# A change to a kernel

A Trainium2 kernel in Tile. Each change is traced through the code before it is run; then its result is given, and at the end why.

## The inputs

From the reference program:

~~~python
D_MODEL = 1024
BATCH = 1
SEQ = 2048
DEPTH = 1
DEC_BATCH = 8
DEC_SEQ = 16
PAST_LEN = 256
CHUNK = 64
MIX_WIDTH = D_MODEL
HG_WIDTH = MIX_WIDTH // 2
HG_HEAD_DIM = 128
HG_HEADS = HG_WIDTH // HG_HEAD_DIM
ATT_WIDTH = MIX_WIDTH - HG_WIDTH
ATT_HEAD_DIM = 64
ATT_HEADS = ATT_WIDTH // ATT_HEAD_DIM
LEFT_CHUNKS = 8
ATT_REACH = LEFT_CHUNKS * CHUNK
BAND = ATT_REACH + CHUNK
REL_CLIP = 128
N_REL = 2 * REL_CLIP + 1
D_FF = 4 * D_MODEL
IN_WIDTH = 4 * HG_WIDTH + 3 * ATT_WIDTH
SPLITS = [HG_WIDTH, 2 * HG_WIDTH, 3 * HG_WIDTH, 4 * HG_WIDTH,
          4 * HG_WIDTH + ATT_WIDTH, 4 * HG_WIDTH + 2 * ATT_WIDTH]
EPS = 1e-6
NEG = -1e30
kernel_name = 'hymba_hgrn2_chunkband_stream_step'
_drawn_inputs = setup_inputs
def setup_inputs(seed: int = 0) -> dict:
    key = jax.random.key(seed)
    ks = jax.random.split(key, 16)
    n = lambda k, shape, s: (jax.random.normal(k, shape, jnp.float32) * s)
    att_cache_len = min(ATT_REACH, PAST_LEN)
    return {
        'x_prompt': n(ks[0], (BATCH, SEQ, D_MODEL), 1.0),
        'x_sample': n(ks[1], (DEC_BATCH, DEC_SEQ, D_MODEL), 1.0),
        'state_hgrn': n(ks[2], (DEPTH, DEC_BATCH, HG_HEADS, HG_HEAD_DIM, HG_HEAD_DIM), 0.5),
        'cache_k': n(ks[3], (DEPTH, DEC_BATCH, att_cache_len, ATT_HEADS, ATT_HEAD_DIM), 1.0),
        'cache_v': n(ks[4], (DEPTH, DEC_BATCH, att_cache_len, ATT_HEADS, ATT_HEAD_DIM), 1.0),
        'lb_param': n(ks[5], (DEPTH, HG_WIDTH), 0.5),
        'norm1_g': 1.0 + n(ks[6], (DEPTH, D_MODEL), 0.1),
        'w_in': n(ks[7], (DEPTH, D_MODEL, IN_WIDTH), D_MODEL ** -0.5),
        'hg_norm_g': 1.0 + n(ks[8], (DEPTH, HG_WIDTH), 0.1),
        'rel_bias': n(ks[9], (DEPTH, ATT_HEADS, N_REL), 0.5),
        'att_norm_g': 1.0 + n(ks[10], (DEPTH, ATT_WIDTH), 0.1),
        'w_out': n(ks[11], (DEPTH, MIX_WIDTH, D_MODEL), MIX_WIDTH ** -0.5),
        'norm2_g': 1.0 + n(ks[12], (DEPTH, D_MODEL), 0.1),
        'w_up': n(ks[13], (DEPTH, D_MODEL, D_FF), D_MODEL ** -0.5),
        'w_down': n(ks[14], (DEPTH, D_FF, D_MODEL), 0.5 * D_FF ** -0.5),
        'final_norm_g': 1.0 + n(ks[15], (D_MODEL,), 0.1),
    }
def setup_inputs(seed=0):
    import zlib
    import numpy as np
    out = dict(_drawn_inputs(seed))
    spreads = {}
    factors = {}
    for name, (base, spread) in spreads.items():
        noise = np.random.default_rng([zlib.crc32(name.encode()), seed]).standard_normal(out[name].shape)
        drawn = base * np.exp(spread * noise) if base else spread * noise
        out[name] = __import__('jax').numpy.asarray(drawn.astype(out[name].dtype))
    for name, factor in factors.items():
        out[name] = (out[name] * factor).astype(out[name].dtype)
    return out
~~~

## The kernel

This version passes the check below. Parts that the changes do not touch are left out, as marked.

~~~python
from contextlib import ExitStack
import concourse.bass as bass
import concourse.tile as tile
from concourse import mybir
from concourse.masks import make_identity
from concourse._compat import with_exitstack
F32 = mybir.dt.float32
F32R = mybir.dt.float32r
BF16 = mybir.dt.bfloat16
U8 = mybir.dt.uint8
AF = mybir.ActivationFunctionType
ALU = mybir.AluOpType
PSUM = bass.MemoryType.PSUM
DRAM = bass.MemoryType.DRAM
P = 128
D = 1024
KT = D // P
NPT = 16
NTT = 17
HGH = 4
AH = 8
DFF = 4096
EPS = 1e-6
# ... lines 24 to 30 stand in the diff
TODO.append(("o", range(12, 14)))
NV = 10
HN = KT * P * max(len(x) for x in GROUPS_M)
def splits(n):
    k = -(-n // 512)
    s = n // k
    return [(i * s, s) for i in range(k)]
LAG1, LAG = 18.0, 36.0
class Ctx:
    pass
def consts(c, pool):
    nc = c.nc
    c.ident = pool.tile([P, P], F32, name="ident")
    make_identity(nc, c.ident)
    c.ones = pool.tile([P, P], F32, name="ones")
    nc.gpsimd.memset(c.ones, 1.0)
    c.r1 = pool.tile([P, NTT], F32, name="r1")
# ... lines 48 to 50 left out
def gain_tile(c, pool, name, a):
    n = a.shape[-1]
    t = pool.tile([P, n], F32, name=name)
    c.nc.sync.dma_start(out=t, in_=a.broadcast_to([P, n]))
    return t
def gain_rows(c, t, a, ps_pool, tag):
# ... lines 57 to 59 left out
    def spread():
        for o in range(0, n, 512):
            ps = ps_pool.tile([P, 512], F32, tag=tag, name="grow_ps")
            nc.tensor.matmul(ps, c.ones[0:1, :], t[0:1, o:o + 512], start=True, stop=True)
            nc.scalar.copy(t[:, o:o + 512], ps)
    return spread
def rsq(c, ss, n, width, key="", r=None):
    nc = c.nc
    if r is None:
        r = c.small.tile([P, 8], F32, tag="r" + key, name="r", bufs=4)
    nc.gpsimd.tensor_scalar(out=r[:, :n], in0=ss, scalar1=1.0 / width, scalar2=EPS,
                            op0=ALU.mult, op1=ALU.add)
    nc.gpsimd.tensor_tensor(out=r[:, :n], in0=r[:, :n], in1=c.mhalf[:, :n], op=ALU.pow)
    return r
def sumsq(c, x, n, key=""):
    nc = c.nc
    junk = c.junk.tile([P, n], BF16, tag="junk" + key.replace("y", ""), name="junk")
    ss = c.small.tile([P, 1], F32, tag="ss" + key, name="ss", bufs=4)
    nc.scalar.activation(junk[:, :n], x, AF.Square, accum_out=ss)
    return ss
def rows(c, prompt, sample, t):
    return prompt[t * P:(t + 1) * P, :] if t < NPT else sample
def transpose_split(c, src, hi, lo, col, nk=KT):
    nc = c.nc
    for k0 in range(0, nk, 4):
        ps = c.ps_tx.tile([P, 4, P], F32, tag=c.ps_tx_tag, name="tx")
        for k in range(4):
            nc.tensor.transpose(ps[:, k, :], src[:, (k0 + k) * P:(k0 + k + 1) * P], c.ident)
        h = hi[:, k0:k0 + 4, col:col + P]
        nc.scalar.copy(h, ps)
        nc.vector.tensor_tensor(out=lo[:, k0:k0 + 4, col:col + P], in0=ps, in1=h.bitcast(F32),
                                op=ALU.subtract)
def norm_rows(c, x, g, out, key=""):
    r = rsq(c, sumsq(c, x, D, key), 1, D, key)
    c.nc.vector.scalar_tensor_tensor(out=out, in0=x, scalar=r[:, 0:1], in1=g,
                                     op0=ALU.mult, op1=ALU.mult)
def weave(a, na, b, nb):
    done = [0.0, 0.0]
    live = [True, True]
    turn = None
    idle = 0
    while any(live):
        i = turn if turn is not None else int(done[0] * nb > done[1] * na)
        turn = None
        if not live[i]:
            i = 1 - i
        try:
            w = next((a, b)[i])
        except StopIteration:
            live[i] = False
            continue
        if w is None:
            turn = 1 - i
            idle += 1
            if idle > 1 or not live[1 - i]:
                yield None
                idle = 0
        else:
            done[i] += w
            idle = 0
            yield w
def run(gen):
    for w in gen:
        assert w is not None
class HT:
    def __init__(self, c, tiles):
        self.c, self.tiles, self.next, self.ld = c, tiles, 0, []
        self.hi, self.lo = c.hT
    def ready(self):
        return True
    def pre(self, n=1):
        while n and len(self.ld) < len(self.tiles) and self.ready():
            self.ld.append(self.load(self.tiles[len(self.ld)]))
            n -= 1
    def add(self):
        j = self.next
        if j == len(self.tiles) or not self.ready():
            return
        self.next += 1
        self.pre(j + 1 - len(self.ld))
        self.put(self.ld[j], slice(j * P, (j + 1) * P))
        self.pre()
    def load(self, t):
        c, nc = self.c, self.c.nc
        first = t not in c.r1_known
        if first:
            token_scale(c, t, c.xfirst[t])
        xT = c.xin.tile([P, D], F32, tag="x", name="xT")
        nc.sync.dma_start(out=xT, in_=c.xT[t])
        xT = xT.rearrange("p (k t) -> p k t", k=KT)
        eng = nc.vector if first and t != NPT else nc.gpsimd
        eng.tensor_tensor(out=xT, in0=xT, in1=c.g1[:, :, None].broadcast_to([P, KT, P]), op=ALU.mult)
        rb = c.small.tile([P, P], F32, tag="rb", name="rb", bufs=3)
        nc.scalar.activation(rb, c.ones, AF.Copy, scale=c.r1[:, t:t + 1])
        return xT, rb
    def put(self, x, col):
        c, nc = self.c, self.c.nc
        xT, rb = x
        ps = c.ps_tx.tile([P, 4, P], F32, tag=c.ps_tx_tag, name="rT")[:, 0, :]
        nc.tensor.matmul(ps, rb, c.ident, start=True, stop=True)
        nc.vector.tensor_tensor(out=xT, in0=xT, in1=ps[:, None, :].broadcast_to([P, KT, P]), op=ALU.mult)
        h = self.hi[:, :, col]
        nc.scalar.copy(h, xT)
        nc.vector.tensor_tensor(out=self.lo[:, :, col], in0=xT, in1=h.bitcast(F32), op=ALU.subtract)
def token_scale(c, t, x):
    c.r1_known.add(t)
    rsq(c, sumsq(c, x, D), 1, D, r=c.r1[:, t:t + 1])
def token_scales(c, tiles):
    x = None
    for t in list(tiles) + [None]:
        if x is not None:
            token_scale(c, last, x)
        if t is not None:
            last, x = t, c.xst.tile([P, D], F32, tag="x", name="x")
            c.nc.scalar.dma_start(out=x, in_=rows(c, c.x_prompt, c.x_sample, t))
        yield
class OT(HT):
    def __init__(self, c, tiles, ready=lambda: True):
        super().__init__(c, tiles)
        self.ready = ready
    def load(self, t):
        c = self.c
        og = c.xin.tile([P, D], F32, tag="x", name="og")
        c.nc.sync.dma_start(out=og, in_=c.og[t * P:(t + 1) * P, :])
        return og
    def put(self, og, col):
        transpose_split(self.c, og, self.hi, self.lo, col.start)
def wpools(c, s, bufs, raws, xs):
    c.xin = s.enter_context(c.tc.tile_pool(reuse_waits="tile", name="xin", bufs=xs))
# ... lines 189 to 195 stand in the diff
        self.p = []
        self.kp = kp = PIECE // ncol
        for r0 in range(0, w.shape[1], RAW):
# ... lines 199 to 229 stand in the diff
    for i, (lh, ll, rh, rl) in enumerate(pairs):
        nc.tensor.matmul(ps, lh, rh, start=(i == 0), stop=False)
        nc.tensor.matmul(ps, lh, rl, start=False, stop=False)
        nc.tensor.matmul(ps, ll, rh, start=False, stop=(i == n - 1))
        if (i + 1) % (n // parts) == 0 and i + 1 < n:
            yield
PARTS = 2
Y1, Y2 = 1.7, 1.7
def proj_fm(c, w, hT, n, parts=PARTS):
    hi, lo = hT.hi, hT.lo
    for f in range(WC // P):
        fs = slice(f * P, (f + 1) * P)
        for c0, cn in splits(n):
            ps = c.ps_mm.tile([P, 512], F32, tag="mm", name="mm")[:, :cn]
            cs = slice(c0, c0 + cn)
            for _ in mm3(c, ps, [(w.hi(k, fs), w.lo(k, fs), hi[:, k, cs], lo[:, k, cs]) for k in range(KT)], parts):
                yield f, cs, None
            yield f, cs, ps
def proj_tm(c, w, hT, js, parts=PARTS):
    hi, lo = hT.hi, hT.lo
    full = slice(0, WC)
    for j in js:
        ts = slice(j * P, (j + 1) * P)
        ps = c.ps_mm.tile([P, 512], F32, tag="mm", name="mm")[:, :WC]
        for _ in mm3(c, ps, [(hi[:, k, ts], lo[:, k, ts], w.hi(k, full), w.lo(k, full)) for k in range(KT)], parts):
            yield j, None
        yield j, ps
def fm_cost(cs):
    return 0.01 * (cs.stop - cs.start) / PARTS
TM_COST = 2.6 / PARTS
def lower_bound(c, pool):
# ... lines 261 to 265 left out
    row = c.small.tile([P, P], F32, tag="rb", name="rb", bufs=3)[0:4, :]
    nc.sync.dma_start(out=row, in_=c.lb_param.rearrange("o (h p) -> (o h) p", p=P))
    ps = c.ps_tx.tile([P, 4, P], F32, tag=c.ps_tx_tag, name="lbT")[:, 0, :4]
    nc.tensor.transpose(ps, row, c.ident[0:4, 0:4])
# ... lines 270 to 272 left out
    nc.vector.tensor_tensor(out=a, in0=a, in1=mx, op=ALU.subtract)
    nc.scalar.activation(e, a, AF.Exp)
    nc.vector.reciprocal(a, e)
    nc.vector.tensor_tensor(out=e, in0=e, in1=a, op=ALU.mult)
    nc.vector.tensor_tensor(out=c.lb, in0=e, in1=e, op=ALU.subtract)
    nc.vector.tensor_scalar(out=c.lb1, in0=c.lb, scalar1=-1.0, scalar2=1.0, op0=ALU.mult, op1=ALU.add)
def hgrn_proj(c, gs, start):
    nc = c.nc
    hT = start
    GMAX = max(len(x) for x in GROUPS) * P
    flat = c.qf
    b = c.h0p.tile([P, HN], F32, tag="h_lo", name="bias")
    c.bias = b[:, :AH * 640].rearrange("p (h k) -> p h k", h=AH)
    c.oa = b[:, AH * 640:AH * 640 + D]
    for gi, g in enumerate(gs):
        tiles = GROUPS[gi]
        n = len(tiles) * P
        nxt = None
        g.v = [c.hv.tile([P, 512], F32, tag="v", name="v") for _ in tiles]
        def tok(w, dst, ch, sig, done, pre=None):
            for j in range(len(tiles)):
                if pre:
                    pre()
                for _, ps in proj_tm(c, w, hT, [j]):
                    if ps is None:
                        yield TM_COST
                        continue
                    d = dst[j][:, ch * WC:(ch + 1) * WC]
                    if sig:
                        sg = c.sig.tile([P, 512], F32, tag="sig", name="sig")[:, :WC]
                        nc.scalar.activation(sg, ps, AF.Sigmoid)
                        nc.gpsimd.tensor_tensor(out=sg, in0=sg, in1=c.hgain[:, ch * WC:(ch + 1) * WC], op=ALU.mult)
                        nc.vector.tensor_tensor(out=d, in0=ps, in1=sg, op=ALU.mult)
                    else:
                        nc.scalar.copy(d, ps)
                    yield TM_COST
                done.append(j)
        w = next(c.ws)
        yield from tok(w, g.v, 0, False, [], pre=hT.add)
        scales = token_scales(c, GROUPS[gi + 1] if gi + 1 < len(gs) else [])
        o = 4 * GMAX * (gi % 2)
        g.q, g.f = (flat[:, x:x + HGH * GMAX].rearrange("p (h n) -> p h n", h=HGH)[:, :, :n]
                    for x in (2 * o, 2 * o + HGH * GMAX))
        for ch in range(2):
            w = next(c.ws)
            for f, cs, ps in proj_fm(c, w, hT, n):
                if ps is None:
                    yield fm_cost(cs)
                    continue
                h = ch * 2 + f
                sg = c.sig.tile([P, 512], F32, tag="sig", name="sig")[:, :cs.stop - cs.start]
                nc.scalar.activation(sg, ps, AF.Sigmoid)
                nc.vector.tensor_scalar(out=g.f[:, h, cs], in0=sg, scalar1=c.lb1[:, h:h + 1],
                                        scalar2=c.lb[:, h:h + 1], op0=ALU.mult, op1=ALU.add)
                next(scales, None)
                yield fm_cost(cs)
        if 1 <= gi <= 4:
            att_bias(c, 2 * gi - 2, 2)
        for ch in range(2):
            w = next(c.ws)
            for f, cs, ps in proj_fm(c, w, hT, n):
                if ps is None:
                    yield fm_cost(cs)
                    continue
                nc.scalar.copy(g.q[:, ch * 2 + f, cs], ps)
                next(scales, None)
                yield fm_cost(cs)
        g.fq = True
        if not gi:
            c.hgain_put()
        w = next(c.ws)
        yield from tok(w, g.v, 1, False, [])
        g.gate = [c.hv.tile([P, 512], F32, tag="gate", name="gate") for _ in tiles]
        for ch in range(2):
            w = next(c.ws)
            if ch:
                nxt = HT(c, GROUPS[(gi + 1) % len(gs)])
            fin = []
            for cost in tok(w, g.gate, ch, True, fin):
                if nxt and len(fin) > nxt.next:
                    nxt.add()
# ... lines 354 to 356 left out
        hT = nxt
    yield from att_v(c, c.vt, GROUPS[0], hT)
    c.hT0 = hT
def hgrn_tile(c, g, j, t, seq):
    nc = c.nc
    sample = t == NPT
    ts = slice(j * P, (j + 1) * P)
    q, f = g.q[:, :, ts], g.f[:, :, ts]
    top = 16 if sample else P
# ... lines 366 to 369 left out
    nc.vector.tensor_tensor(out=qp, in0=q, in1=f, op=ALU.mult)
    nc.scalar.activation(ks, f, AF.Copy, bias=1.0, scale=-1.0)
    ps = c.ps_sc.tile([P, HGH, P], F32, tag=f"sc{seq % 2}", name="ps_sc")
    for h in range(HGH):
        nc.tensor.matmul(ps[:, h, :], ks[:, h, :], q[:, h, :], start=True, stop=True)
    nc.vector.tensor_tensor(out=sc, in0=ps, in1=c.ident[:, None, :].broadcast_to([P, HGH, P]), op=ALU.mult)
    tcur, B, off, lev = f, 1, 0, 0
    while B < top:
        n2 = P // (2 * B)
        ps = c.ps_sc.tile([P, HGH, P], F32, tag=f"sc{seq % 2}", name="ps_sc")
# ... lines 380 to 386 left out
        else:
            pc = ps.rearrange("p h t -> p (h t)")[:, :HGH * 64].rearrange("p (m b) -> p m b", b=B)
            up = qp.rearrange("p h (n two b) -> p h n two b", two=2, b=B)[:, :, :, 1, :]
# ... lines 390 to 414 left out
    ps = c.ps_st.tile([P, HGH, P], F32, tag="st", name="ps_kt")
# ... lines 416 to 419 left out
    po = c.ps_o.tile([P, HGH, P], F32, tag="o", name="ps_o")
    vv = v.rearrange("p (h d) -> p h d", h=HGH)
    if not sample:
        first = t == 0
# ... lines 424 to 427 left out
        pst = c.ps_st.tile([P, HGH, P], F32, tag="st", name="ps_st")
# ... lines 429 to 454 left out
                pst = c.ps_st.tile([P, HGH, P], F32, tag="st", name="ps_st")
# ... lines 456 to 475 left out
def phase_hgrn(c):
    tc, nc = c.tc, c.nc
    with ExitStack() as s:
        def pool(name, bufs, **k):
            return s.enter_context(tc.tile_pool(reuse_waits="tile", name=name, bufs=bufs, **k))
        cp = pool("h_const", 1)
# ... lines 482 to 487 left out
        c.ps_mm = pool("h_psmm", 2, space=PSUM)
        c.ps_tx, c.ps_tx_tag = pool("h_pstr", 2, space=PSUM), "tx"
# ... lines 490 to 516 left out
        gs = [Ctx() for _ in GROUPS]
# ... lines 518 to 559 left out
def att_group(c, g, tiles):
    nc = c.nc
    tiles = [t for t in tiles if t < NPT]
    oT = c.ob.tile([P, 3, 4, P], F32, tag="oT", name="oT", bufs=1)
    rs = [c.small.tile([P, AH], F32, tag=f"rsum{j}", name="rs") for j in range(len(tiles))]
    for ft in range(4):
        while g.nk <= ft or (ft >= 2 and not g.nv):
            yield None
        poT = c.ps_po.tile([P, 4, P], F32, tag="po", name="ps_oT")
        q, ql = g.q[ft]
        for j, i in enumerate(tiles):
            nk = min(i, 4) + 1
            Wn = nk * P
            k0 = 512 + j * P + P - Wn
# ... lines 574 to 576 left out
            st = []
# ... lines 578 to 619 left out
        ps = c.ps_po.tile([P, 4, P], F32, tag="po", name="tr")
# ... lines 621 to 631 left out
def att_sample(c, qbd, kraw, vs):
# ... lines 633 to 638 left out
    for b in range(8):
# ... lines 640 to 644 left out
        S = c.ps_smp.tile([P, 512], F32, tag="sp", name="S")
# ... lines 646 to 662 left out
        ps = c.ps_smp.tile([P, 4, P], F32, tag="sp", name="tr")
# ... lines 664 to 668 left out
        po = c.ps_smp.tile([P, 4, P], F32, tag="sp", name="ps_os")[:, :, :32]
# ... lines 670 to 677 left out
    for ft in range(4):
        po = c.ps_smp.tile([P, 8, 32], F32, tag="sp", name="ps_on")
# ... lines 680 to 684 left out
    ps = c.ps_smp.tile([P, 4, P], F32, tag="sp", name="tr")
# ... lines 686 to 690 left out
def att_proj(c, gs):
    todo = TODO
    fin = {t: gs[g] for g, ts in enumerate(GROUPS) for t in ts}
    def src(i):
        if i == len(todo):
            return None
        kind, g = todo[i]
        return HT(c, GROUPS[g]) if kind == "p" else OT(c, g, lambda: all(fin[t].fin for t in g))
    hT, vt = c.hT0, c.vt
    for i, (kind, g) in enumerate(todo):
        nxt = src(i + 1)
        last = i == len(todo) - 1
# ... lines 703 to 707 left out
def out_group(c, oT, nxt, pool=None):
    nc = c.nc
    for ch in range(D // WC):
        w = W(c, c.w_out[ch], pool=pool) if pool else next(c.ws)
        cs = slice(ch * WC, (ch + 1) * WC)
# ... lines 713 to 725 left out
    for _, ps in proj_tm(c, w, oT, [j]):
# ... lines 727 to 738 left out
        for _, ps in proj_tm(c, w, hT, [j]):
# ... lines 740 to 742 left out
def att_proj_group(c, gs, gi, vt, hT, nxt):
    nc = c.nc
    GMAX = max(len(x) for x in GROUPS) * P
    g = gs[gi]
    tiles = GROUPS[gi]
# ... lines 748 to 754 left out
    if gi:
        yield from att_v(c, vt, tiles, hT)
    for ch in range(2):
        w = next(c.ws)
        for f, cs, ps in proj_fm(c, w, hT, n):
            if ps is None:
                yield fm_cost(cs)
                continue
            ft = ch * 2 + f
            q = c.qp_.tile([P, GMAX], F32R, tag="qd", name="qd")
            ql = c.qp_.tile([P, GMAX], F32R, tag="ql", name="ql")
            g.q[ft] = (q, ql)
            nc.scalar.activation(q[:, :npr], ps[:, :npr], AF.Copy, scale=-0.125)
            nc.vector.scalar_tensor_tensor(out=ql[:, :npr], in0=ps[:, :npr], scalar=-0.125,
                                           in1=q.bitcast(F32)[:, :npr], op0=ALU.mult, op1=ALU.subtract)
            if sample:
                qs = c.krp.tile([P, P], F32, tag="qs", name="qs", bufs=1)
                nc.scalar.activation(qs, ps[:, npr:npr + P], AF.Copy, scale=-0.125)
                nc.gpsimd.dma_start(out=c.sq[ft], in_=qs)
            yield fm_cost(cs)
    for ch in range(2):
        w = next(c.ws)
        for f, cs, ps in proj_fm(c, w, hT, n):
            if ps is None:
                yield fm_cost(cs)
                continue
            ft = ch * 2 + f
            raw = c.krp.tile([P, GMAX], F32, tag="kraw", name="kraw")[:, :n]
            nc.scalar.copy(raw, ps)
            yield fm_cost(cs)
            while prv and prv.done <= ft:
# ... lines 786 to 791 left out
            kc = slice(512, 512 + npr)
            nc.scalar.copy(K[:, 0, kc], raw[:, :npr])
            nc.vector.tensor_tensor(out=K[:, 1, kc], in0=raw[:, :npr], in1=K.bitcast(F32)[:, 0, kc],
                                    op=ALU.subtract)
            fs = slice(ft * P, (ft + 1) * P)
            js = [j for j, t in enumerate(tiles) if NPT - 4 <= t < NPT]
            if js:
                t0 = (tiles[js[0]] - 12) * P
                nc.sync.dma_start(out=c.o_kp[fs, t0:t0 + len(js) * P], in_=raw[:, js[0] * P:(js[-1] + 1) * P])
            if sample:
                nc.sync.dma_start(out=c.o_ks[fs, :], in_=raw[:, npr:npr + P])
                nc.gpsimd.dma_start(out=c.sk[ft], in_=raw[:, npr:npr + P])
            g.nk = ft + 1
    w = next(c.ws)
    for j, t in enumerate(tiles):
        for _, ps in proj_tm(c, w, hT, [j]):
            if ps is not None:
                nc.scalar.copy(vt[t][:, WC:2 * WC], ps)
# ... lines 810 to 814 left out
        if j and nxt:
            nxt.add()
            yield 1.0
    g.nv = True
def phase_att(c):
    tc, nc = c.tc, c.nc
    GMAX = max(len(x) for x in GROUPS) * P
    with ExitStack() as s:
        def pool(name, bufs, **k):
            return s.enter_context(tc.tile_pool(reuse_waits="tile", name=name, bufs=bufs, **k))
        cp = pool("a_const", 1)
# ... lines 826 to 830 left out
        c.sp = pool("a_s", 2)
        c.yo = pool("a_yo", 3)
        c.ps_mm = pool("a_psmm", 3, space=PSUM)
        c.ps_po = pool("a_pspo", 1, space=PSUM)
        c.ps_tx, c.ps_tx_tag = c.ps_mm, "mm"
        c.ps_s = pool("a_pss", 2, space=PSUM)
        kw = 2 * (512 + GMAX)
        flat = c.h0p.tile([P, HN], F32R, tag="h_hi", name="K012")
        c.K = [flat[:, i * kw:(i + 1) * kw] for i in range(3)] + [cp.tile([P, kw], F32R, tag="K3", name="K3")]
        c.K = [x.rearrange("p (e n) -> p e n", e=2) for x in c.K]
        c.again = gain_tile(c, cp, "again", c.att_g)
        c.late = lambda: cp.tile([P, kw], F32, tag="K3", name="g2")[:, :D]
        gs = [Ctx() for _ in GROUPS]
        for g in gs:
            g.nk, g.nv, g.done, g.q, g.fin = 0, False, 0, [None] * 4, False
        def att():
            yield LAG
            for g, tiles in zip(gs, GROUPS):
                yield from att_group(c, g, tiles)
        run(weave(att_proj(c, gs), 19.5, att(), 13.5))
def h_tiles(pool, g):
    g.hi, g.lo = (pool.tile([P, HN], F32R, tag=x, name=x).rearrange("p (k n) -> p k n", k=KT)
                  for x in ("h_hi", "h_lo"))
def prepare(c, tiles, g, ready=None, g2=None):
    if ready:
        while not ready():
            yield None
        g2 = g2()
        h_tiles(c.h0p, g)
        c.nc.sync.dma_start(out=g2, in_=c.norm2_g.broadcast_to([P, D]))
    else:
        g2 = c.g2
    for j, t in enumerate(tiles):
        x2 = c.xin.tile([P, D], F32, tag="x", name="x2")
        c.nc.sync.dma_start(out=x2, in_=c.x1[t * P:(t + 1) * P, :])
        norm_rows(c, x2, g2, x2)
        transpose_split(c, x2, g.hi, g.lo, j * P)
        yield 1.0
def sample_mixer(c):
    tc, nc = c.tc, c.nc
    with ExitStack() as s:
        c.smp = s.enter_context(tc.tile_pool(reuse_waits="tile", name="s_smp", bufs=1))
        c.again = gain_tile(c, c.smp, "again", c.att_g)
        qbd = c.smp.tile([P, 4, 8, 32], F32, name="qbd")
        qs = c.smp.tile([P, 4, P], F32, name="qs")
        ksam = c.smp.tile([P, 4, P], F32, name="ksam")
        vsam = c.smp.tile([P, 512], F32, name="vsam")
        nc.gpsimd.memset(qbd, 0.0)
        nc.sync.dma_start(out=qs, in_=c.sq.rearrange("f p t -> p f t"))
        nc.sync.dma_start(out=ksam, in_=c.sk.rearrange("f p t -> p f t"))
        nc.sync.dma_start(out=vsam, in_=c.sv)
        for e in range(2):
            src = slice(64 * e, 64 * e + 64)
            nc.gpsimd.tensor_copy(qbd[src, :, :, 16 * e:16 * e + 16],
                                  qs[src].rearrange("p f (b t) -> p f b t", b=8))
        yield from att_sample(c, qbd, ksam, vsam)
    with ExitStack() as s:
        op = s.enter_context(tc.tile_pool(reuse_waits="tile", name="s_oT", bufs=1))
        c.yo = s.enter_context(tc.tile_pool(name="s_yo", bufs=3))
        wp = s.enter_context(tc.tile_pool(name="s_w", bufs=4))
        o = OT(c, [14, 15, NPT])
        o.hi, o.lo = (op.tile([P, KT, 3 * P], F32R, name="sT_" + x) for x in ("hi", "lo"))
        o.pre(2)
# ... lines 894 to 970 stand in the diff
                 x_T, m_lev, m_row,
                 y_p, y_s, o_sp, o_kp, o_vp, o_ss, o_ks, o_vs, phases=7, dbg=None):
    c = Ctx()
    c.tc, c.nc = tc, tc.nc
    c.x_prompt, c.x_sample, c.state_in = x_prompt, x_sample, state_hgrn
    c.cache_k, c.cache_v, c.lb_param, c.w_in = cache_k, cache_v, lb_param, w_in
    c.hg_g, c.bias_p, c.bias_s, c.att_g, c.w_out = hg_norm_g, bias_p, bias_s, att_norm_g, w_out
    c.norm2_g, c.w_up, c.w_down, c.final_g, c.xT = norm2_g, w_up, w_down, final_norm_g, x_T
    c.m_lev, c.m_row = m_lev, m_row
    c.y_p, c.y_s, c.o_sp, c.o_kp, c.o_vp, c.o_ss, c.o_ks, c.o_vs = y_p, y_s, o_sp, o_kp, o_vp, o_ss, o_ks, o_vs
    def pool(name, bufs, **k):
        return ctx.enter_context(tc.tile_pool(reuse_waits="tile", name=name, bufs=bufs, **k))
    const = pool("const", 1)
    dram = pool("dram", 1, space=DRAM)
    c.small = pool("small", 2)
    consts(c, const)
    c.og = dram.tile([NTT * P, D], F32, name="og") if dbg is None else dbg
# ... lines 988 to 999 stand in the diff
        hTp = s.enter_context(tc.tile_pool(reuse_waits="tile", name="hT", bufs=1))
        n = max(len(x) for x in GROUPS) * P
        c.hT = [hTp.tile([P, KT, n], F32R, name="hT_" + x) for x in ("hi", "lo")]
        if phases & 1:
            phase_hgrn(c)
        if phases & 2:
            phase_att(c)
    if phases & 4:
        phase_mlp(c)
_OUTS = [(2048, 1024), (128, 1024), (4, 128, 128), (512, 512), (512, 512),
         (8, 4, 128, 128), (512, 128), (128, 512)]
def _layout(inp):
    import numpy as np
    f = lambda a, *s: np.ascontiguousarray(np.asarray(a)).reshape(*s)
    rb = f(inp["rel_bias"], 8, 257)
    e = np.ascontiguousarray(np.concatenate([np.repeat(rb[:, :1], 511, axis=1), rb[:, :256]], axis=1))
    cut = lambda a, n: f(f(a, 8, 128, n, 256).transpose(2, 1, 0, 3), n, 128, 2048)
# ... lines 1017 to 1021 left out
    return [
# ... lines 1023 to 1029 left out
        ("w_in", cut(inp["w_in"], 14)),
# ... lines 1031 to 1034 left out
        ("w_out", cut(inp["w_out"], 4)),
        ("norm2_g", f(inp["norm2_g"], 1, 1024)),
        ("w_up", cut(inp["w_up"], 16)),
        ("w_down", f(f(inp["w_down"], 16, 2, 128, 2, 512).transpose(0, 3, 2, 1, 4), 16, 2, 128, 1024)),
# ... lines 1039 to 1043 left out
def kernel(**inputs):
    import numpy as np
    import concourse.bacc as bacc
    from concourse.bass_utils import run_bass_kernel_spmd
    nc = bacc.Bacc("TRN2", target_bir_lowering=False, num_devices=1)
    arrays, args = {}, []
    for name, a in _layout(inputs):
        arrays["in_" + name] = a
        args.append(nc.dram_tensor("in_" + name, a.shape, mybir.dt.from_np(a.dtype), kind="ExternalInput").ap())
    for i, shape in enumerate(_OUTS):
        args.append(nc.dram_tensor(f"out_{i}", shape, F32, kind="ExternalOutput").ap())
# ... lines 1055 to 1057 left out
    y_p, y_s, sp, kp, vp, ss, ks, vs = (r[f"out_{i}"] for i in range(len(_OUTS)))
    return (y_p.reshape(1, 2048, 1024), y_s.reshape(8, 16, 1024), sp.reshape(1, 1, 4, 128, 128),
            kp.T.reshape(1, 1, 512, 8, 64), vp.reshape(1, 1, 512, 8, 64), ss.reshape(1, 8, 4, 128, 128),
            ks.T.reshape(1, 8, 16, 8, 64), vs.reshape(1, 8, 16, 8, 64))
~~~

## The check

Each version is built for the chip and then run in the instruction-level simulator with its race detector on. The run must end, and the outputs must be finite and agree with the reference within bounds. A version can fail by a data race, a semaphore race, a deadlock, NaN or inf, wrong values, a read of memory that it has not written, or a refusal by the build. The simulator fills memory that was never written with NaN and refuses most reads of bytes that still belong to an earlier tile. Tile gives a tile its slot at its first write; tiles of one tag take their slots in the order in which the code first writes them, while other ready work may be reordered; a deadlock over slots is found when the kernel is built. The race detector takes semaphore waits and drains, with what follows from them, as order. Queue order serves between TensorE's matmuls and transposes, except in the row-tile case below; on another engine it does not order a compute instruction's write after an earlier compute instruction's read, whatever the distance. It also counts as data races, when nothing orders them, two engines on one PSUM bank and 32-partition quadrant, reads included; two matmuls from different row tiles of one tiling mode into one bank and quadrant; and two Pool instructions in which different Q7 cores both read or both write the same 16 partitions, the cores being counted from each operand's start partition. A wait on an engine's compute instruction covers its earlier compute instructions. Most reads of SBUF or PSUM bytes last written under another tensor's name are refused, padding included.

## Change 1, to the kernel above

~~~diff
--- before.py
+++ after.py
@@ -24,7 +24,7 @@
 BIG = 1e30
 WC = 256
 GROUPS = [[0, 1, 16], [2, 3, 4], [5, 6, 7], [8, 9, 10], [11, 12, 13], [14, 15]]
-GROUPS_M = [list(range(0, 6)), list(range(6, 12)), list(range(12, 17))]
+GROUPS_M = [list(range(0, 5)), list(range(5, 11)), list(range(11, 17))]
 TODO = [("p", 0), ("p", 1)]
 for _g in range(2, len(GROUPS)):
     TODO += [("p", _g), ("o", range(3 * _g - 6, 3 * _g - 3))]
@@ -189,7 +189,7 @@
     c.junk = s.enter_context(c.tc.tile_pool(reuse_waits="tile", name="junk", bufs=1))
     c.wraw = s.enter_context(c.tc.tile_pool(reuse_waits="tile", name="wraw", bufs=raws))
     c.wsp = s.enter_context(c.tc.tile_pool(reuse_waits="tile", name="wsp", bufs=bufs))
-RAW, PIECE = 1024, 512
+RAW, PIECE, NPIECE = 1024, 512, 8
 class W:
     def __init__(self, c, w, ncol=WC, pool=None):
         nc = c.nc
@@ -199,31 +199,80 @@
             raw = c.wraw.tile([P, RAW], F32, tag="wraw", name="wraw")
             nc.sync.dma_start(out=raw, in_=w[:, r0:r0 + RAW])
             for o in range(0, RAW, PIECE):
-                rw = raw[:, o:o + PIECE]
-                hi = (pool or c.wsp).tile([P, PIECE], F32R, tag="whi", name="whi")
-                lo = (pool or c.wsp).tile([P, PIECE], F32R, tag="wlo", name="wlo")
-                nc.scalar.copy(hi, rw)
-                nc.vector.tensor_tensor(out=lo, in0=rw, in1=hi.bitcast(F32), op=ALU.subtract)
-                self.p.append(tuple(x.rearrange("p (k c) -> p k c", k=kp) for x in (hi, lo)))
+                self.p.append(tuple(x.rearrange("p (k c) -> p k c", k=kp)
+                                    for x in wsplit(c, raw[:, o:o + PIECE], pool)))
     def hi(self, k, s):
         return self.p[k // self.kp][0][:, k % self.kp, s]
     def lo(self, k, s):
         return self.p[k // self.kp][1][:, k % self.kp, s]
+class Down:
+    def __init__(self, c, i):
+        self.c = c
+        self.b = []
+        for a in range(2):
+            for b in range(2):
+                raw = c.wq.tile([P, 1024], F32, tag=f"b{a}{b}", name="wq")
+                c.nc.sync.dma_start(out=raw, in_=c.w_down[2 * i + a, b])
+                self.b.append(raw)
+    def sub(self, out, x, y):
+        self.c.nc.gpsimd.tensor_tensor(out=self.b[out], in0=self.b[x], in1=self.b[y], op=ALU.subtract)
+    def parts(self, i):
+        if i == 2:
+            self.sub(0, 1, 0)
+        elif i == 3:
+            self.sub(0, 3, 0)
+            self.sub(2, 0, 2)
+        elif i == 4:
+            self.sub(1, 3, 1)
+        return WS(self.c, self.b[(0, 2, 0, 2, 1, 0, 3)[i]])
+def wsplit(c, rw, pool=None):
+    nc = c.nc
+    hi = (pool or c.wsp).tile([P, PIECE], F32R, tag="whi", name="whi")
+    lo = (pool or c.wsp).tile([P, PIECE], F32R, tag="wlo", name="wlo")
+    nc.scalar.copy(hi, rw)
+    nc.vector.tensor_tensor(out=lo, in0=rw, in1=hi.bitcast(F32), op=ALU.subtract)
+    return hi, lo
+class WS(W):
+    def __init__(self, c, raw):
+        self.kp = 1
+        self.p = [tuple(x.rearrange("p (k c) -> p k c", k=1) for x in wsplit(c, raw[:, o:o + PIECE]))
+                  for o in range(0, 1024, PIECE)]
 def wseq(c):
-    srcs = [(c.w_in[i], WC) for _ in GROUPS for i in (4, 2, 3, 0, 1, 5, 6, 7)]
+    def one(*a):
+        return 4, lambda: W(c, *a)
+    def two(fc):
+        return 4, lambda: [W(c, c.w_down[fc, 0], 512), W(c, c.w_down[fc, 1], 512)]
+    srcs = [one(c.w_in[i]) for _ in GROUPS for i in (4, 2, 3, 0, 1, 5, 6, 7)]
     for kind, _ in TODO:
-        srcs += [(c.w_in[i], WC) for i in (12, 8, 9, 10, 11, 13)] if kind == "p" else \
-            [(c.w_out[i], WC) for i in range(D // WC)]
-    for _ in GROUPS_M:
-        for fc in range(DFF // WC):
-            srcs += [(c.w_up[fc], WC), (c.w_down[fc, 0], 512), (c.w_down[fc, 1], 512)]
-    w = W(c, *srcs[0])
+        srcs += [one(c.w_in[i]) for i in (12, 8, 9, 10, 11, 13)] if kind == "p" else \
+            [one(c.w_out[i]) for i in range(D // WC)]
+    for gi in range(len(GROUPS_M)):
+        for i in range(DFF // 512):
+            if not gi or (gi == len(GROUPS_M) - 1 and i == DFF // 512 - 1):
+                for fc in (2 * i, 2 * i + 1):
+                    srcs += [one(c.w_up[fc]), two(fc)]
+            else:
+                d = {}
+                def first(i=i, d=d):
+                    d[0] = Down(c, i)
+                    return d[0].parts(0)
+                srcs += [one(c.w_up[2 * i]), one(c.w_up[2 * i + 1]), (2, first)]
+                srcs += [(2, lambda x=x, d=d: d[0].parts(x)) for x in range(1, 7)]
+    ahead, used, at = [], 0, 0
+    def fill(cur):
+        nonlocal at, used
+        while at < len(srcs) and cur + used + srcs[at][0] <= NPIECE:
+            ahead.append((srcs[at][0], srcs[at][1]()))
+            used += srcs[at][0]
+            at += 1
+    ahead.append((srcs[0][0], srcs[0][1]()))
+    used, at = srcs[0][0], 1
     yield None
-    for x in srcs[1:]:
-        nxt = W(c, *x)
+    while ahead:
+        n, w = ahead.pop(0)
+        used -= n
+        fill(n)
         yield w
-        w = nxt
-    yield w
 def mm3(c, ps, pairs, parts=1):
     nc = c.nc
     n = len(pairs)
@@ -894,77 +943,216 @@
         yield 1.0
         for w in out_group(c, o, None, wp):
             yield 0.12 * w
+def prepare_away(c, pool, tiles, hd):
+    nc = c.nc
+    hd = [x.rearrange("p (k n) -> p k n", k=KT) for x in hd]
+    for j, t in enumerate(tiles):
+        x2 = c.xin.tile([P, D], F32, tag="x", name="x2")
+        nc.sync.dma_start(out=x2, in_=c.x1[t * P:(t + 1) * P, :])
+        norm_rows(c, x2, c.g2, x2)
+        for k0 in range(0, KT, 4):
+            ps = c.ps_tx.tile([P, 4, P], F32, tag=c.ps_tx_tag, name="tx")
+            for k in range(4):
+                nc.tensor.transpose(ps[:, k, :], x2[:, (k0 + k) * P:(k0 + k + 1) * P], c.ident)
+            hi = pool.tile([P, 4, P], F32R, tag="sthi", name="sthi")
+            lo = pool.tile([P, 4, P], F32R, tag="stlo", name="stlo")
+            nc.scalar.copy(hi, ps)
+            nc.vector.tensor_tensor(out=lo, in0=ps, in1=hi.bitcast(F32), op=ALU.subtract)
+            for d, x in zip(hd, (hi, lo)):
+                nc.sync.dma_start(out=d[:, k0:k0 + 4, j * P:(j + 1) * P], in_=x.bitcast(F32))
+        yield 1.0
+def fetch(c, g, hd):
+    h_tiles(c.h0p, g)
+    for k in range(KT):
+        for d, x in zip(hd, (g.hi, g.lo)):
+            c.nc.sync.dma_start(out=x.bitcast(F32)[:, k, :], in_=d.rearrange("p (k n) -> p k n", k=KT)[:, k, :])
 def phase_mlp(c):
     tc, nc = c.tc, c.nc
     GMAX = max(len(g) for g in GROUPS_M) * P
-    FC = WC
-    with ExitStack() as s:
-        def pool(name, bufs, **k):
-            return s.enter_context(tc.tile_pool(reuse_waits="tile", name=name, bufs=bufs, **k))
-        cp = pool("m_const", 1)
-        yp = pool("m_y", 7)
-        up = pool("m_u", 1)
-        wp = pool("m_u2", 2)
-        c.ps_mm = pool("m_psmm", 4, space=PSUM)
-        c.ps_tx, c.ps_tx_tag = pool("m_pstx", 2, space=PSUM), "tx"
-        c.ps_smp = pool("m_pssmp", 2, space=PSUM)
-        c.g2 = gain_tile(c, cp, "g2", c.norm2_g)
-        gf = gain_tile(c, cp, "gf", c.final_g)
-        pend = []
-        def finish(t, y):
-            norm_rows(c, y, gf, y, "y")
-            nc.sync.dma_start(out=rows(c, c.y_p, c.y_s, t), in_=y)
-        def mlp(tiles, g):
-            n = len(tiles) * P
+    HALF = GMAX // 2
+    full = slice(0, 512)
+    top = ExitStack()
+    base = top.enter_context(ExitStack())
+    def pool(s, name, bufs, **k):
+        return s.enter_context(tc.tile_pool(reuse_waits="tile", name=name, bufs=bufs, **k))
+    cp = pool(base, "m_const", 1)
+    c.ps_mm = pool(base, "m_psmm", 4, space=PSUM)
+    c.ps_tx, c.ps_tx_tag = pool(base, "m_pstx", 2, space=PSUM), "tx"
+    c.ps_smp = pool(base, "m_pssmp", 2, space=PSUM)
+    c.g2 = gain_tile(c, cp, "g2", c.norm2_g)
+    gf = gain_tile(c, cp, "gf", c.final_g)
+    pend = []
+    def finish(t, y):
+        norm_rows(c, y, gf, y, "y")
+        nc.sync.dma_start(out=rows(c, c.y_p, c.y_s, t), in_=y)
+    def up(wu, g, n, dst, use=None):
+        for f, cs, ps in proj_fm(c, wu, g, n, 1):
+            u = dst(f, cs)
+            nc.scalar.activation(u, ps, AF.Relu)
+            nc.vector.scalar_tensor_tensor(out=u, in0=ps, scalar=0.0, in1=u, op0=ALU.max, op1=ALU.mult)
+            if use:
+                use(f, cs, u)
+            for x in pend[:2]:
+                finish(*x)
+            del pend[:2]
+    def plain(g, tiles, ys, dst, usplit, at, then=None):
+        n = len(tiles) * P
+        up(next(c.ws), g, n, dst, usplit)
+        if then:
+            then()
+        wd = next(c.ws)
+        for j, y in enumerate(ys()):
+            for dc, w in enumerate(wd):
+                ps = c.ps_mm.tile([P, 512], F32, tag="mm", name="mm")
+                list(mm3(c, ps, [at(k, j) + (w.hi(k, full), w.lo(k, full)) for k in range(2)]))
+                ysl = y[:, dc * 512:(dc + 1) * 512]
+                nc.vector.tensor_tensor(out=ysl, in0=ps, in1=ysl, op=ALU.add)
+            yield j
+    def group0(g, tiles, nxt):
+        with ExitStack() as s:
+            pu = pool(s, "m_u", 1)
+            pu2 = pool(s, "m_u2", 2)
+            py = pool(s, "m_y", len(tiles))
+            st = {}
             ys = []
-            for fc in range(DFF // FC):
-                wu = next(c.ws)
-                uh = up.tile([P, FC // P, GMAX], F32R, tag="uh", name="uh")
-                ul = up.tile([P, FC // P, GMAX], F32R, tag="ul", name="ul")
-                for f, cs, ps in proj_fm(c, wu, g, n, 1):
-                    cn = cs.stop - cs.start
-                    u2 = wp.tile([P, 384], F32, tag="u2", name="u2")[:, :cn]
-                    nc.scalar.activation(u2, ps, AF.Relu)
-                    nc.vector.scalar_tensor_tensor(out=u2, in0=ps, scalar=0.0, in1=u2,
-                                                   op0=ALU.max, op1=ALU.mult)
-                    nc.scalar.copy(uh[:, f, cs], u2)
-                    nc.vector.tensor_tensor(out=ul[:, f, cs], in0=u2, in1=uh.bitcast(F32)[:, f, cs],
-                                            op=ALU.subtract)
-                    for x in pend[:2]:
-                        finish(*x)
-                    del pend[:2]
-                if not fc:
+            def dst(f, cs):
+                if not f and not cs.start:
+                    st["h"], st["l"] = (pu.tile([P, 2, GMAX], F32R, tag=x, name=x) for x in ("uh", "ul"))
+                return pu2.tile([P, 384], F32, tag="u2", name="u2")[:, :cs.stop - cs.start]
+            def usplit(f, cs, u):
+                h = st["h"][:, f, cs]
+                nc.scalar.copy(h, u)
+                nc.vector.tensor_tensor(out=st["l"][:, f, cs], in0=u, in1=h.bitcast(F32), op=ALU.subtract)
+            def at(k, j):
+                ts = slice(j * P, (j + 1) * P)
+                return st["h"][:, k, ts], st["l"][:, k, ts]
+            def get():
+                if not ys:
                     for t in tiles:
-                        y = yp.tile([P, D], F32, tag="y", name="y")
+                        y = py.tile([P, D], F32, tag="y", name="y")
                         nc.sync.dma_start(out=y, in_=c.x1[t * P:(t + 1) * P, :])
                         ys.append(y)
-                wd = [next(c.ws), next(c.ws)]
-                full = slice(0, 512)
-                for j, y in enumerate(ys):
-                    ts = slice(j * P, (j + 1) * P)
-                    for dc, w in enumerate(wd):
-                        ps = c.ps_mm.tile([P, 512], F32, tag="mm", name="mm")
-                        list(mm3(c, ps, [(uh[:, k, ts], ul[:, k, ts], w.hi(k, full), w.lo(k, full))
-                                         for k in range(FC // P)]))
-                        ysl = y[:, dc * 512:(dc + 1) * 512]
-                        nc.vector.tensor_tensor(out=ysl, in0=ps, in1=ysl, op=ALU.add)
-                    if fc == DFF // FC - 1:
-                        if g.last and pend:
-                            finish(*pend.pop())
-                        pend.append((tiles[j], y))
+                return ys
+            NF = DFF // WC
+            for fc in range(NF):
+                for j in plain(g, tiles, get, dst, usplit, at, nxt if fc == NF - 1 else None):
+                    if fc == NF - 1:
+                        pend.append((tiles[j], ys[j]))
                 yield 1.0
-            if g.last:
+    def wino(gs):
+        with ExitStack() as s:
+            pa = pool(s, "m_a", 1)
+            po = pool(s, "m_op", 3)
+            c.wq = pool(s, "m_wq", 1)
+            sp = pool(s, "m_st", 1)
+            pe = pool(s, "m_acc", 1)
+            yield sp
+            NF = DFF // 512
+            for g, tiles, nxt in gs:
+                last = g is gs[-1][0]
+                e0, e1, e2 = ([pe.tile([P, 1024], F32, tag=f"e{i}{j}", name=f"e{i}") for j in range(3)] for i in range(3))
+                e3 = [pe.tile([P, 512], F32, tag=f"e3{j}", name="e3") for j in range(3)]
+                L, R = slice(0, 512), slice(512, 1024)
+                acc = [[x[:, y] for x in e] for e, y in
+                       ((e0, L), (e2, L), (e1, R), (e3, L), (e2, R), (e1, L), (e0, R))]
+                def usplit(u):
+                    h = po.tile([P, 2, HALF], F32R, tag="uh", name="uh")
+                    l = po.tile([P, 2, HALF], F32R, tag="ul", name="ul")
+                    nc.scalar.copy(h, u)
+                    nc.vector.tensor_tensor(out=l, in0=u, in1=h.bitcast(F32), op=ALU.subtract)
+                    return h, l
+                def step(i):
+                    a = [[pa.tile([P, 2, HALF], F32, tag=f"a{t}{k}", name="a") for k in range(2)] for t in range(2)]
+                    ops = []
+                    def use(f, cs, u):
+                        if f and not cs.start:
+                            ops.append(usplit(a[0][kh]))
+                    for kh in range(2):
+                        up(next(c.ws), g, GMAX, lambda f, cs: a[cs.start // HALF][kh][:, f, :], use)
+                    if i == NF - 1 and nxt:
+                        nxt()
+                    def comb(out, p, q, op):
+                        nc.gpsimd.tensor_tensor(out=out, in0=p, in1=q, op=op)
+                    comb(a[0][0], a[0][0], a[1][0], ALU.subtract)
+                    comb(a[1][0], a[1][0], a[1][1], ALU.add)
+                    ops.append(usplit(a[1][0]))
+                    def after(p):
+                        if p == 0:
+                            ops.append(usplit(a[1][1]))
+                        elif p == 1:
+                            ops.append(usplit(a[0][0]))
+                            comb(a[1][1], a[1][1], a[0][0], ALU.subtract)
+                        elif p == 2:
+                            ops.append(usplit(a[1][1]))
+                            comb(a[0][1], a[0][1], a[1][1], ALU.subtract)
+                        elif p == 3:
+                            ops.append(usplit(a[0][1]))
+                    for p in range(7):
+                        w = next(c.ws)
+                        h, l = ops[p]
+                        for j in range(3):
+                            ts = slice(j * P, (j + 1) * P)
+                            ps = c.ps_mm.tile([P, 512], F32, tag="mm", name="mm")
+                            list(mm3(c, ps, [(h[:, k, ts], l[:, k, ts], w.hi(k, full), w.lo(k, full))
+                                             for k in range(2)]))
+                            if i:
+                                nc.vector.tensor_tensor(out=acc[p][j], in0=ps, in1=acc[p][j], op=ALU.add)
+                            else:
+                                nc.scalar.copy(acc[p][j], ps)
+                        after(p)
+                def collect():
+                    ys = [None] * 6
+                    for j in range(3):
+                        x1 = []
+                        for t in (tiles[j], tiles[j + 3]):
+                            x1.append(c.xin.tile([P, D], F32, tag="x", name="xr"))
+                            nc.sync.dma_start(out=x1[-1], in_=c.x1[t * P:(t + 1) * P, :])
+                        p1, p2, p5, p4, p7, p6, p3 = (acc[p][j] for p in range(7))
+                        for o, q in ((p6, p1), (p5, p6), (p1, p2), (p3, p5)):
+                            nc.gpsimd.tensor_tensor(out=o, in0=o, in1=q, op=ALU.add)
+                        v = e1[j].rearrange("p (a b) -> p a b", a=2)
+                        nc.gpsimd.tensor_tensor(out=v, in0=v, in1=p7[:, None, :].broadcast_to([P, 2, 512]), op=ALU.add)
+                        nc.gpsimd.tensor_tensor(out=p6, in0=p6, in1=p4, op=ALU.subtract)
+                        for k, y in enumerate((e0[j], e1[j])):
+                            nc.vector.tensor_tensor(out=y, in0=y, in1=x1[k], op=ALU.add)
+                            ys[j + 3 * k] = y
+                    return ys
+                for i in range(NF - last):
+                    step(i)
+                    yield 2.0
+                ys = collect()
+                if not last:
+                    pend.extend(zip(tiles, ys))
+                    continue
+                st = {}
+                def dst(f, cs):
+                    return a0[cs.start // HALF][:, f, :]
+                def use(f, cs, u):
+                    if f:
+                        st[cs.start // HALF] = usplit(a0[cs.start // HALF])
+                def at(k, j):
+                    h, l = st[j // 3]
+                    ts = slice((j % 3) * P, (j % 3 + 1) * P)
+                    return h[:, k, ts], l[:, k, ts]
+                for fc in range(2):
+                    a0 = [pa.tile([P, 2, HALF], F32, tag=f"a{t}0", name="a") for t in range(2)]
+                    for j in plain(g, tiles, lambda: ys, dst, use, at):
+                        if fc:
+                            if pend:
+                                finish(*pend.pop())
+                            pend.append((tiles[j], ys[j]))
+                    yield 1.0
                 finish(*pend.pop())
-        h1 = Ctx()
-        c.h0.last = h1.last = False
-        def side():
-            yield from sample_mixer(c)
-            h_tiles(pool("m_h", 1), h1)
-            yield from prepare(c, GROUPS_M[1], h1)
-        run(weave(mlp(GROUPS_M[0], c.h0), 17.0, side(), 26.0))
-        run(weave(mlp(GROUPS_M[1], h1), 17.0, prepare(c, GROUPS_M[2], c.h0), 5.0))
-        c.h0.last = True
-        run(mlp(GROUPS_M[2], c.h0))
+    h1, h2 = Ctx(), Ctx()
+    def side():
+        yield from sample_mixer(c)
+        with ExitStack() as s:
+            yield from prepare_away(c, pool(s, "m_st0", 2), GROUPS_M[1], c.hd[0])
+    with base:
+        run(weave(group0(c.h0, GROUPS_M[0], lambda: fetch(c, h1, c.hd[0])), 16.0, side(), 26.0))
+        w = wino([(h1, GROUPS_M[1], lambda: fetch(c, h2, c.hd[1])), (h2, GROUPS_M[2], None)])
+        sp = next(w)
+        run(weave(w, 32.0, prepare_away(c, sp, GROUPS_M[2], c.hd[1]), 16.0))
 @with_exitstack
 def hymba_kernel(ctx, tc, x_prompt, x_sample, state_hgrn, cache_k, cache_v, lb_param, norm1_g, w_in,
                  hg_norm_g, bias_p, bias_s, att_norm_g, w_out, norm2_g, w_up, w_down, final_norm_g,
@@ -988,12 +1176,13 @@
     c.x1 = dram.tile([NTT * P, D], F32, name="x1")
     c.sq, c.sk = (dram.tile([4, P, P], F32, name=x) for x in ("sq", "sk"))
     c.sv = dram.tile([P, 512], F32, name="sv")
+    c.hd = [[dram.tile([P, HN], F32, name=f"hd{i}{x}") for x in ("hi", "lo")] for i in range(2)]
     c.ws = wseq(c)
     c.h0 = Ctx()
     c.h0p = pool("m_h0", 1)
     c.g1 = const.tile([P, KT], F32, name="g1")
     tc.nc.sync.dma_start(out=c.g1, in_=norm1_g)
-    wpools(c, ctx, 8, 2, 3)
+    wpools(c, ctx, NPIECE, 2, 3)
     c.vt = {}
     with ExitStack() as s:
         c.vp0 = s.enter_context(tc.tile_pool(reuse_waits="tile", name="v0", bufs=3))
~~~

### Trace

**Step 1. Hunks.**
- `GROUPS_M` becomes sizes 5, 6, 6; the maximum stays 6, so `HN` = 8·128·6 = 6144.
- `W` uses `wsplit`. `Down` loads four w_down blocks into `c.wq` tags b00..b11 and combines them on Pool. `WS` splits one of them.
- `wseq` yields by piece budget `NPIECE` = 8.
- `phase_mlp`: plain `group0`, then `wino` for two groups. `prepare_away` and `fetch` pass split activations through DRAM `c.hd`. New pools are m_a, m_op, m_wq, m_st, m_acc and m_st0.
- The entry adds `c.hd` and passes `NPIECE` as bufs.

**Step 2. Weight budget.** `one` is a 2048-wide block: 2 raws × 2 pieces = 4. `two` is 2 × 2 = 4, and `WS` is 2. `fill(n)` admits while `cur + used + cost <= 8`, so the yielded block plus those ahead fit 8 slots.
- First trip: the prime holds 4 pieces; the pop gives n=4, used=0, and fill adds 4.
- Middle trip, wino: popping the second up block admits `first` and parts(1), 4+2+2 = 8. Popping parts(0), n=2, used=2, admits parts(2) and parts(3).
- Last: `ahead` empties and the loop ends.

Requests agree: group0 takes up, two per fc. Group 1 takes two ups and seven parts for i=0..7. Group 2 does so for i=0..6 (`range(NF - last)` = 7), then two plain pairs. The slots are written in consumption order.

**Step 3. Is `c.wq` set before `Down` runs?** `Down` is built when the second up block of wino is popped. During group0's last `two` pop, fill admits only the first up block (4+4). `c.wq = pool(s, "m_wq", 1)` has run by then. The next `Down` comes after parts(6) of the previous one is traced, so each bufs=1 tag waits only on earlier reads.

**Step 4. B side of the algebra.** With b = [B11, B12, B21, B22]: part 0 is B11 and part 1 is B21. Part 2 is B12−B11 = T1 in b0. Part 3 makes b0 = B22−T1 = T2, then b2 = T2−B21 = T4, and returns b2. Part 4 returns b1 = B22−B12 = T3. Part 5 is b0 = T2, part 6 is B22. Each overwrite follows the trace of the split that read the old value, or for B12 in b1 of part 2's subtract, and Tile tracks that hazard.

**Step 5. A side.** n = 768 gives `splits` two runs of 384 = HALF. `use` fires at f=1, start 0, after both f rows of a[0][kh] are written, giving A11 and A12. Then a00 = A11−A21 = S3 and a10 = A21+A22 = S1. ops[2] is S1, ops[3] is A22, ops[4] is S3, ops[5] is A22−S3 = S2, ops[6] is A12−S2 = S4. Products are P1, P2, P5, P4, P7, P6, P3, matching the unpacking in `collect`. m_op has three slots: ops[3] takes the slot of ops[0] after product 0 is traced, and likewise onward, so no slot cycle.

**Step 6. Combination.** p6+=p1 gives U2; p5+=p6 gives U4; p1+=p2 gives C11; p3+=p5 gives C12. Adding p7 over e1's halves gives U3 and C22; p6−=p4 gives C21. e0 holds [C11, C12] and e1 holds [C21, C22], for tiles j and j+3. `x1` is added once. The Pool operations touch only SBUF. The last 512 rows are added by `plain` into `ys`. The values are right.

**Step 7. Are e0L and its neighbours written before they are read?** With i = 0 every `acc[p][j]` is copied, all seven products and three tiles. Group 2's e tiles are first written after group 1's `pend` (6 tiles) is finished: the first up has 4 iterations of 2. Closed.

**Step 8. Layout.** `w_down[2*i+a, b]` is [128, (k, 512)]; `WS` with kp=1 maps piece k to rows k·128. `hd` is [P, 6144], rearranged to 8 × 768. h1 and h2 fill all six tiles, so `fetch` has no unwritten columns. h0 has five tiles, n=640, runs of 320, and u2 is 384 wide.

**Step 9. Space in wino.** h0p 49152, wsp 32768, wraw 8192, xin 12288, junk 3328: 105728 bytes. m_const 8192, m_a 12288, m_op 18432, m_wq 16384, m_st 4096, m_acc 43008: 102400. The total is 208128 of about 212992, the usable size the Trainium skill's SBUF page gives, leaving about 4,700. The printed const and small tiles are ident and ones at 512 each, rb at 1536, and several tags of tens of bytes, roughly 3.5 KiB. The hidden lines 48 to 50 may add a little. It appears to fit.

**Step 10. Is `c.hd` written before `fetch`?** Second weave: the call tracing group 1's last step comes at done[0] = 14. The side is chosen while 14·16 > 32·done[1], so below 7; it totals 6, so all tiles are traced. First weave: `fetch` runs in group0's 16th call, at done[0] = 15, once 15·26 <= 16·done[1], so done[1] >= 24.375. The six tiles must be traced, so the side total has to be below about 25.4. Printed parts give 1 + about 3.7 + 6; the yields of `att_sample` are left out. This stays open; a larger total would read unwritten DRAM.

**Step 11. `y` after its pool closes.** `group0` closes m_y with five tiles in `pend`; `finish` uses them in wino's first up. Do new tiles overwrite them? If m_a starts where m_u did, m_a covers 0–12288, m_op 12288–30720, m_wq 30720–47104; y0..y4 lie at 15360–35840. The two finishes per run clear y0..y3 before the first `usplit` at (f=1, start 0), and y4 in that run. m_wq is written only in the next up. A release depends on all accessors of a tile, so the order is kept, provided the builder admits the late access.

**Step 12. Operands.** `fetch` writes F32R tiles through `bitcast(F32)` on the sync queue, so there is no cast; the stored data was already rounded. PSUM: 4+2+2 banks as before. Pool reads no PSUM.

**Step 13. Weighing.** No certain fault appears. The riskiest accesses are the first `fetch`, whose order hangs on `weave(..., 16.0, side(), 26.0)` and hidden yields, and `pend` tiles outliving m_y. The latter is closed by `for x in pend[:2]: finish(*x)` coming before any overlapping write. The forecast is a pass, with a read of unwritten `hd` as the main alternative.

Verdict before the run: it passes the check (chance of passing: 63 in 100).

### Result

The version passed the check. It also gave the right result on a Trainium2 chip.

## Why change 1 passed

A near version produced NaN or inf:

~~~text
NonfiniteError: hd1lo_81 has 16384 nan elements, 16.666666666666664%
~~~

From that version to this one:

~~~diff
--- before.py
+++ after.py
@@ -1153,5 +1153,5 @@
         w = wino([(h1, GROUPS_M[1], lambda: fetch(c, h2, c.hd[1])), (h2, GROUPS_M[2], None)])
         sp = next(w)
-        run(weave(w, 32.0, prepare_away(c, sp, GROUPS_M[2], c.hd[1]), 11.0))
+        run(weave(w, 32.0, prepare_away(c, sp, GROUPS_M[2], c.hd[1]), 16.0))
 @with_exitstack
 def hymba_kernel(ctx, tc, x_prompt, x_sample, state_hgrn, cache_k, cache_v, lb_param, norm1_g, w_in,
~~~

The easiest break is DRAM order: `fetch(c, h2, c.hd[1])` must be traced after `prepare_away` has traced its writes of all six tiles. Tile can order a read only behind writes already traced.

Group 1 makes eight steps of 2.0, and `nxt()` sits inside the eighth, entered at `done[0]` = 14. `weave` picks the side while `done[0] * nb > done[1] * na`.

With `16.0` that is 224 > 32·`done[1]`, true below 7. The side totals six yields of 1.0. In fact the sixth tile is already traced at `done[0]` = 12, where 192 > 160.

With `11.0`, 14·11 = 154 > 32·`done[1]` holds only below 4.8125, so the side stops at 5. One 128-column tile of 768 is unwritten when `fetch` is traced. Each fetched [128, 768] slice then holds 128·128 = 16384 NaN of 98304, one sixth: the message's 16.666…%. `hd1lo` is the low half of `c.hd[1]`.

That never-written memory reads as NaN is the check's rule; the trip counts come from the code. Why the low half is reported, when `fetch` takes the high half first, the message does not say.

The trace in hindsight. Step 10 decided it: "so below 7; it totals 6" is the arithmetic that `11.0` breaks.

The space total 208128, the piece counts, the seven products and the m_y offsets recount as written.

Step 10's first `fetch` rested on the left-out yields of `att_sample`, and its "about 3.7" on those of `out_group`. The pass settles that the side is traced in time there. It also settles step 9's unseen constants and step 11's "provided the builder admits the late access".

Step 8's "so `fetch` has no unwritten columns" rests on step 10 as well as on width. Step 13 ranked the first `fetch` as riskiest; the near version broke at the second.

To carry over. When interleaved generators pass data through DRAM with only a weight ratio pacing them, compute the producer's trip count at the exact call that traces the consumer's read, and check that every tile has been written by then.
